# A change to a kernel

A Trainium2 kernel in Tile. Each change is traced through the code before it is run; then its result is given, and at the end why.

## The inputs

From the reference program:

~~~python
D_MODEL = 1024
BATCH = 1
SEQ = 512
DEPTH = 1
N_META = 16
D_SSD = D_MODEL
D_CONF = D_MODEL
D_MIX = D_SSD + D_CONF
SSD_HEADDIM = 64
SSD_HEADS = D_SSD // SSD_HEADDIM
SSD_GROUPS = 4
SSD_HPG = SSD_HEADS // SSD_GROUPS
SSD_STATE = 128
SSD_CONV = 4
SSD_CHUNK = 128
D_XBC = D_SSD + 2 * SSD_GROUPS * SSD_STATE
CONF_KERNEL = 31
D_IN = D_SSD + D_XBC + SSD_HEADS + 2 * D_CONF
PEER_HEADS = 8
PEER_NKEYS = 128
PEER_EXPERTS = PEER_NKEYS * PEER_NKEYS
PEER_DKEY = 256
PEER_TOPK = 16
PEER_BLOCK = 256
EPS = 1e-5
HEAD_DIM = 64
N_Q_HEADS = 8
N_KV_HEADS = 2
Q_REP = N_Q_HEADS // N_KV_HEADS
ATTN_WIDTH = N_Q_HEADS * HEAD_DIM
KV_WIDTH = N_KV_HEADS * HEAD_DIM
WINDOW = 128
ATTN_BLOCK = 128
N_GMLP_GROUPS = 8
GMLP_WIDTH = D_MODEL - ATTN_WIDTH
GMLP_GROUP_DIM = GMLP_WIDTH // N_GMLP_GROUPS
CHUNK = 128
MIX_WIDTH = ATTN_WIDTH + GMLP_WIDTH
IN_WIDTH = ATTN_WIDTH + 2 * KV_WIDTH + 2 * GMLP_WIDTH
N_EXPERTS = 32
TOP_K = 4
D_FF = D_MODEL
SWIGLU_LIMIT = 7.0
SWIGLU_ALPHA = 1.702
def setup_inputs(seed=0):
    out = dict(first_inputs(seed))
    for name, value in second_inputs(seed + 1).items():
        if name != "x":
            out[name + "_2"] = value
    return out
def setup_inputs(seed=0):
    import zlib
    import numpy as np
    out = dict(_drawn_inputs(seed))
    spreads = {}
    factors = {'ssd_conv_b': 2.778,
     'ssd_D': 10.657,
     'conf_conv_b': 3.146,
     'conf_ln_g': 2.779,
     'conf_ln_b': 5.152,
     'b_in_2': 3.62,
     'sinks_2': 49.815,
     'ln_v_g_2': 6.527,
     'ln_v_b_2': 24.121,
     'b_spatial_2': 4.153,
     'b_router_2': 4.347,
     'b_gate_2': 8.0,
     'b_up_2': 8.0,
     'b_down_2': 6.364,
     'ln2_b_2': 2.852,
     'ssd_norm_w': 2.751,
     'norm_ffn_w': 2.884,
     'b_out_2': 2.699}
    for name, (base, spread) in spreads.items():
        noise = np.random.default_rng([zlib.crc32(name.encode()), seed]).standard_normal(out[name].shape)
        drawn = base * np.exp(spread * noise) if base else spread * noise
        out[name] = __import__('jax').numpy.asarray(drawn.astype(out[name].dtype))
    for name, factor in factors.items():
        out[name] = (out[name] * factor).astype(out[name].dtype)
    return out
~~~

## The kernel

This version passes the check below. Parts that the changes do not touch are left out, as marked.

~~~python
from contextlib import ExitStack
import numpy as np
import concourse.bass as bass
import concourse.tile as tile
from concourse import mybir
F32 = mybir.dt.float32
F32R = mybir.dt.float32r
BF = mybir.dt.bfloat16
I32 = mybir.dt.int32
U32 = mybir.dt.uint32
AF = mybir.ActivationFunctionType
OP = mybir.AluOpType
# ... lines 13 to 30 left out
def layout(i):
# ... lines 32 to 37 left out
    for j in range(8):
        cols.append(np.arange(3088 + 128 * j, 3088 + 128 * (j + 1)))
        cols.append(np.arange(4112 + 128 * j, 4112 + 128 * (j + 1)))
    cols.append(np.arange(2048, 3072))
    cols.append(np.arange(1024, 2048))
# ... lines 43 to 69 left out
    for n in ("gate", "up", "down"):
# ... lines 71 to 73 left out
                              f["b_out_2"][0], f["ln1_g_2"][0], f["ln1_b_2"][0], f["ln2_g_2"][0],
                              f["ln2_b_2"][0]])[None]
    o["w_q"] = f["peer_w_query"][0].reshape(8, 128, 16, 128).transpose(2, 1, 0, 3).reshape(16, 128, 1024)
    sk = np.stack([f["peer_sub_keys_1"][0], f["peer_sub_keys_2"][0]], axis=1)
    o["sk"] = sk.transpose(3, 0, 1, 2).reshape(128, 2048)
    o["w_dn"] = f["peer_w_down"][0]
# ... lines 80 to 88 stand in the diff
YEND = 128 * NBIG + 64 * (32 - NBIG)
A_R = (5.3, 5.1, 5.3)
A_NP = 5
A_F = (0, 2, 2, 2, 1, 1, 2, 2, 1, 1, 1, 1, 1, 1, 2, 2)
class K:
    def __init__(self, tc, A):
        self.tc = tc
        self.nc = tc.nc
        self.A = A
    def pool(self, st, name, bufs=1, space=None, side=None):
# ... lines 99 to 101 left out
        return st.enter_context(self.tc.tile_pool(name=name, bufs=bufs, **kw))
    def bank(self, name="ps"):
        return self.ps.tile([128, 512], F32, name=name, tag="ps")
    def mm3(self, ps, a, b, start, stop):
        nc = self.nc
        nc.tensor.matmul(ps, a[0], b[0], start=start, stop=False)
        nc.tensor.matmul(ps, a[0], b[1], start=False, stop=False)
        nc.tensor.matmul(ps, a[1], b[0], start=False, stop=stop)
    def setup(self, st):
        self.cp = self.pool(st, "cp")
        self.sm = self.pool(st, "sm")
        self.ps = self.pool(st, "ps", bufs=8, space=bass.MemoryType.PSUM)
# ... lines 114 to 119 left out
        self.smap = dp.tile([64, 128, 2 * NT], F32, name="smap")
        self.consts()
    def consts(self):
# ... lines 123 to 127 left out
        nc.gpsimd.affine_select(self.ident, ones, pattern=[[-1, 128]], compare_op=OP.is_equal, fill=0.0,
# ... lines 129 to 134 left out
        self.identb = c.tile([128, 128], BF, name="identb")
        nc.vector.tensor_copy(self.identb, self.ident)
        self.negb = c.tile([128, 128], BF, name="negb")
# ... lines 138 to 148 left out
    def rstd(self, *args, **kw):
        for _ in self.rstd_steps(*args, **kw):
            pass
    def rstd_steps(self, out, ss, scale, pool=None):
# ... lines 153 to 158 left out
        nc.vector.tensor_scalar(v, ss, scale, EPS, op0=OP.mult, op1=OP.add)
# ... lines 160 to 163 left out
        for _ in range(3):
# ... lines 165 to 175 left out
    def phase_a(self):
        nc, tc, A, h = self.nc, self.tc, self.A, self.h
# ... lines 178 to 188 left out
        CW = {0: tuple(w0.tile([128, 8, 256], F32R, name=n, bufs=1) for n in ("cw0h", "cw0l"))}
# ... lines 190 to 199 left out
        W, HL = {}, {}
        def wload(i):
            if i < 42:
                W[i] = ip.tile([128, 1024], F32, name="wf", bufs=3)
                if i >= 40:
                    k0 = 8 + 4 * (i - 40)
                    nc.sync.dma_start(W[i].rearrange("p (k f) -> p k f", k=4), A["w_o"][:, k0:k0 + 4, :256])
                elif 16 <= i < 24:
                    n, kk = divmod(i - 16, 4)
                    nc.sync.dma_start(W[i].rearrange("p (k f) -> p k f", k=2),
                                      A["w_z"][:, 2 * kk:2 * kk + 2, n * 512:(n + 1) * 512])
                else:
                    nc.sync.dma_start(W[i], A["w_ch"][i if i < 16 else i - 8])
        def wsplit(i):
            if i < 40:
                HL[i] = self.split(ip, W.pop(i), [128, 1024], "w", bufs=3, lo_eng=nc.gpsimd)
            elif i < 42:
                ks = slice(4 * (i - 40), 4 * (i - 39))
                w = W.pop(i).rearrange("p (k f) -> p k f", k=4)
                nc.scalar.copy(CW[0][0][:, ks], w)
                nc.gpsimd.tensor_sub(CW[0][1][:, ks], w, CW[0][0][:, ks])
        with ExitStack() as s2:
# ... lines 222 to 234 left out
            for t in (1, 2, 0, 3, 4):
                _, o, n = SP5[t]
# ... lines 237 to 239 left out
                for q in range(2):
# ... lines 241 to 245 left out
                    nc.scalar.copy(ut[:, 4 * q:4 * q + 4, o:o + n], p4)
# ... lines 247 to 254 left out
            nc.scalar.copy(rs[:, :272], p[0][:, :272])
            nc.vector.tensor_copy(rs[:, 272:], p[1][:, :256])
            for k in range(8):
                u = pp.tile([128, 528], F32, name="u", bufs=2)
                nc.vector.scalar_tensor_tensor(u, ut[:, k], self.c("nmw", k), rs, op0=OP.mult, op1=OP.mult)
                nc.scalar.copy(uh[:, k], u)
                (nc.vector if k % 3 == 1 else nc.gpsimd).tensor_tensor(ul[:, k], u, uh[:, k], op=OP.subtract)
            nc.scalar.copy(wdh, wdt)
# ... lines 263 to 265 left out
        HALF = (slice(0, 272), slice(272, 528))
        NP = A_NP
        dve, pool, done, summed = [], [], set(), []
# ... lines 269 to 280 left out
        def tap():
            while dve:
                g = dve.pop(0)
# ... lines 284 to 296 left out
        def offload(n):
            while n and pool:
                c = next(pool[0], None)
                if c is None:
                    pool.pop(0)
                elif c:
# ... lines 303 to 306 left out
        def decays():
# ... lines 308 to 311 left out
            elif scal is not None and scal not in dve:
                scal = None
                cum = self.ssd_cumsum(dta)
        def chunk(i):
            hi, lo = HL.pop(i)
            ps = (self.bank("pa")[:, :272], self.bank("pb")[:, :256])
            for k in range(8):
                ks = slice(k * 128, (k + 1) * 128)
                for q in range(2):
                    self.mm3(ps[q], (hi[:, ks], lo[:, ks]), (uh[:, k, HALF[q]], ul[:, k, HALF[q]]), k == 0, k == 7)
            return ps
        def conf(j, pa, pg):
            glu = glus[j % 5]
            sg = gp.tile([128, 528], F32, name="sg", bufs=4)
            for q in range(2):
                nc.scalar.activation(sg[:, HALF[q]], pg[q], AF.Sigmoid)
# ... lines 328 to 341 left out
            def on_pool():
                a2 = gp.tile([128, 512], F32, name="acc2", bufs=1)
                for q in range(31 - NP, 31):
                    tm = a2 if q == 31 - NP else gp.tile([128, 528], F32, name="sg", bufs=4)[:, :512]
                    nc.scalar.activation(tm, glu[:, 16 + q:528 + q], AF.Copy, scale=self.cv[:, o + q:o + q + 1])
# ... lines 347 to 357 left out
                summed.append(j)
                yield 1
            dve.append(on_dve())
            pool.append(on_pool())
        def xconv(j, pc):
            pre = pres[j % 2]
            jj = j + 8 if j < 8 else j - 8
            acc = gp.tile([128, 528], F32, name="acc", bufs=2)
            o = CV["scw"][0] + 4 * jj
            for q in range(2):
                nc.scalar.copy(pre[:, 3 + HALF[q].start:3 + HALF[q].stop], pc[q])
            nc.scalar.activation(acc, pre[:, :528], AF.Identity, bias=self.c("scb", jj), scale=self.cv[:, o:o + 1])
# ... lines 370 to 373 left out
            return lambda: nc.scalar.activation(xbc[:, jj, :], acc, AF.Silu)
# ... lines 375 to 394 left out
        for n in range(2):
            pz = [self.bank("pz") for _ in range(4)]
            for kk in range(4):
# ... lines 398 to 401 left out
                hi, lo = HL.pop(i)
                for k2 in range(2):
                    k = 2 * kk + k2
                    ks = slice(k2 * 512, (k2 + 1) * 512)
                    for t in range(4):
                        ts = slice(16 + t * 128, 144 + t * 128)
# ... lines 408 to 496 left out
        XT, BT, CB, XD, XW, LL, SS, Y = {}, {}, {}, {}, {}, {}, {}, {}
        def trans(c):
            _, o, n = SP5[c]
# ... lines 500 to 532 left out
        def state(c):
            n = SP5[c][2]
            Sn = SS[c + 1] = sp.tile([128, 1024], F32, name="S", bufs=2)
            S = SS.get(c)
# ... lines 537 to 549 left out
        def ymm(c, g):
            _, o, n = SP5[c]
            L = LL.pop((c, g))
            if g == 0:
                Y[c] = sp.tile([128, 1024], F32, name="y", bufs=1)
                nc.gpsimd.tensor_mul(v3(Y[c]), v3(XT[c]), self.r("dsk")[:, :, None].to_broadcast([128, 16, 64]))
            y = Y[c]
            py = self.bank("py")
            for q in range(4):
                hs = slice((4 * g + q) * 64, (4 * g + q + 1) * 64)
# ... lines 560 to 562 left out
            gs = slice(g * 256, (g + 1) * 256)
            yo = sp.tile([128, 256], F32, name="yo", bufs=2)
            nc.vector.tensor_mul(v3(yo), v3(py[:, 256:]), ea[:, c, 4 * g:4 * g + 4][:, :, None].to_broadcast([128, 4, 64]))
            nc.vector.tensor_add(yo, yo, py[:, :256])
# ... lines 567 to 569 left out
        def gnorm(c):
            y = Y[c]
# ... lines 572 to 586 left out
        for _ in norm:
# ... lines 588 to 593 left out
        def csplit(t):
            ts = slice(t * 128, (t + 1) * 128)
            nc.scalar.copy(clh[:, :, ts], cvo[:, :, ts])
            (nc.gpsimd if t % 2 else nc.vector).tensor_tensor(cll[:, :, ts], cvo[:, :, ts], clh[:, :, ts], op=OP.subtract)
# ... lines 598 to 603 left out
        at = [0]
        def cload(i):
            if i < 28 and i not in CF:
                q, kk = 1 + i // 4, i % 4
                half, n = divmod(q, 4)
                k0 = 2 * kk if half else 8 + 2 * kk
                CF[i] = wr.tile([128, 2, 256], F32, name="cwf", bufs=3)
                nc.sync.dma_start(CF[i], A["w_o"][:, k0:k0 + 2, n * 256:(n + 1) * 256])
        def csteps(n):
            while at[0] < min(n, 28):
# ... lines 614 to 621 left out
                hi, lo = CW[q]
                ks = slice(2 * kk, 2 * kk + 2)
                cload(i)
                w = CF.pop(i)
                nc.scalar.copy(hi[:, ks], w)
                nc.gpsimd.tensor_tensor(lo[:, ks], w, hi[:, ks], op=OP.subtract)
# ... lines 628 to 633 left out
        NG, cap = [0], [24]
        def group(q, t):
            hi, lo = CW[q]
            lh, ll = (clh, cll) if q < 4 else LH
            ts = slice(t * 128, (t + 1) * 128)
            p = self.bank("po")[:, :256]
            for k in range(8):
                self.mm3(p, (lh[:, k, ts], ll[:, k, ts]), (hi[:, k], lo[:, k]), k == 0, k == 7)
            hs = h[:, t, q % 4 * 256:(q % 4 + 1) * 256]
            nc.vector.tensor_add(hs, hs, p)
            NG[0] += 1
            csteps(min(NG[0] + 3, cap[0]))
# ... lines 646 to 670 left out
        def lhs(t):
# ... lines 672 to 674 left out
            for q in range(2):
# ... lines 676 to 682 left out
                ks = slice(4 * q, 4 * q + 4)
                nc.scalar.copy(lh[:, ks], f3(x))
                nc.gpsimd.tensor_sub(ll[:, ks], f3(x), lh[:, ks])
        n = 0
        for c in range(1, 5):
            if c < 4:
                state(c)
            for g in range(4):
# ... lines 691 to 697 left out
                for _ in range(A_F[n]):
# ... lines 699 to 704 left out
        for _ in fill:
# ... lines 706 to 709 left out
        for _ in fill:
# ... lines 711 to 790 left out
    def topk(self, bpool, pool, v, ix, idx, gate, pairs=None):
# ... lines 792 to 794 left out
        B4 = [128, 8, 16, 16]
        v_4 = lambda a: a.rearrange("p (h a b) -> p h a b", h=8, a=16)
        cand = big()
        nc.vector.tensor_tensor(v_4(cand), v4[:, :, 0, :][:, :, :, None].to_broadcast(B4),
                                v4[:, :, 1, :][:, :, None, :].to_broadcast(B4), op=OP.add)
# ... lines 800 to 815 left out
        for q in range(2):
            oh = v_4(big())
            nc.vector.tensor_tensor(oh, abf[:, q][:, :, :, None].to_broadcast(B4),
                                    self.io128[:, None, None, :16].to_broadcast(B4), op=OP.is_equal)
            yield 2.2
            nc.vector.tensor_mul(oh, oh, ix4[:, :, q, :][:, :, None, :].to_broadcast(B4))
            yield 2.2
            nc.vector.tensor_reduce(e2[:, q], oh, axis=AX.X, op=OP.add)
# ... lines 824 to 839 left out
    def gate_map(self, pool, t, e2, gate):
        nc = self.nc
        pT = pool.tile([128, 3, 128], F32, name="gmT", bufs=1)
# ... lines 843 to 845 left out
        nc.scalar.copy(pT, p[:, :384].rearrange("p (q t) -> p q t", q=3))
        yield 0.0
        pend = None
        def flush(last):
            stage, q, b, oh = pend
            p = self.bank("pgm")
            for w in range(4):
                nc.tensor.matmul(p[:, w * 128:(w + 1) * 128], oh[:, 1, w], oh[:, 0, w], start=True, stop=True)
            nc.scalar.copy(stage[:, :, 4 * q:4 * q + 4].rearrange("p i t -> p t i"),
                           p.rearrange("p (t i) -> p t i", t=4))
            if q == 3:
                nc.scalar.dma_start(self.gmap[(t - NG) * 8 + b], stage.rearrange("p i t -> p (i t)"))
        for b in range(8):
            stage = pool.tile([128, 128, 16], F32, name="gst", bufs=2)
            for q in range(4):
                oh = pool.tile([128, 2, 4, 128], F32, name="oh", bufs=2)
                t0 = b * 16 + q * 4
# ... lines 863 to 871 stand in the diff
        flush(True)
    def gather_tiles(self, tiles, up):
        nc, A = self.nc, self.A
        n = len(tiles)
        seq = [("d", 0, s) for s in range(128)]
        for i in range(n):
            for j in range(32):
                seq.append(("u", i, j))
                seq += [("d", i + 1, s) for s in range(4 * j, 4 * j + 4)] if i + 1 < n else []
        todo = []
        for c, i, j in seq:
            if c == "d":
                todo.append((A["w_dn"], tiles[i][2][:, j:j + 1]))
            else:
                todo += [(A["w_up"], tiles[i][3][:, 32 * g + j:32 * g + j + 1]) for g in range(4)]
        bufs, act, aT, P = [], {}, {}, {}
        done = issued = 0
        for c, i, j in seq:
            w = 1 if c == "d" else 4
            while issued < min(len(todo), done + GB - 1):
                u = self.gup.tile([128, 1024], F32, name="gu", bufs=GB)
                nc.gpsimd.indirect_dma_start(out=u, out_offset=None, in_=todo[issued][0],
                                             in_offset=bass.IndirectOffsetOnAxis(ap=todo[issued][1], axis=0))
                bufs.append(u)
                issued += 1
            us = [bufs.pop(0) for _ in range(w)]
            done += w
            t, xn, _, _, gate = tiles[i]
            if c == "d":
                if j == 0:
                    act[i] = self.a_pool.tile([128, 128], F32, name="act", bufs=2)
                nc.vector.scalar_tensor_tensor(us[0], us[0], 1.0, xn, op0=OP.mult, op1=OP.mult,
                                               accum_out=act[i][:, j:j + 1])
                if j == 127:
                    nc.scalar.activation(act[i], act[i], AF.Gelu)
                    yield 0.0
                    nc.vector.tensor_mul(act[i], act[i], gate.rearrange("p h k -> p (h k)"))
                    p = self.bank("pgt")
                    nc.tensor.transpose(p[:, :128], act[i], self.ident)
                    aT[i] = self.a_pool.tile([128, 128], F32, name="aT", bufs=2)
                    nc.scalar.copy(aT[i], p[:, :128])
# ... lines 913 to 934 stand in the diff
                        hs = self.h[:, t, q * 512:(q + 1) * 512]
                        nc.vector.tensor_add(hs, hs, P[i][q])
            yield 1.0 * w
    def phase_b(self):
        nc, A, h = self.nc, self.A, self.h
        credit = {}
        def take(gen, budget):
            credit[gen] = credit.get(gen, 0.0) + budget
            while credit[gen] > 0:
                c = next(gen, None)
                if c is None:
# ... lines 946 to 951 left out
        with ExitStack() as st:
            st.enter_context(self.tc.manual_schedule())
            bp = self.pool(st, "bp")
            self.xst = ExitStack()
            xp = self.pool(self.xst, "xp", side="right")
            xh = self.xh = xp.tile([128, 8, 512], F32R, name="xh")
            xl = self.xl = xp.tile([128, 8, 512], F32R, name="xl")
            gup = self.gup = self.pool(self.xst, "gup", side="right")
            xg = [bp.tile([128, 1024], F32, name=f"xn{t}") for t in range(NG)]
            idx = [[bp.tile([128, 128], I32, name=f"idx{t}{q}") for q in range(2)] for t in range(NG)]
            e2 = [None] * NG + [bp.tile([128, 2, 8, 16], F32, name=f"pr{t}") for t in range(NG, 4)]
# ... lines 963 to 976 stand in the diff
                if i < len(seq):
# ... lines 978 to 986 stand in the diff
                at[0] += 1
                wload(i + 3)
                wsplit(i + 2)
                return HL.pop(i)
            s1 = ExitStack()
            sp = self.pool(s1, "b1")
# ... lines 993 to 998 stand in the diff
                qx = self.pool(s2, "qx")
                qp = self.pool(s2, "qp")
                for j in range(3):
                    wload(j)
                fw = self.row(qp, "fw")
                sk = qp.tile([128, 2048], F32, name="sk")
# ... lines 1005 to 1008 left out
                xn = xg + [qx.tile([128, 1024], F32, name="xn", bufs=2) for t in range(3 - NG)]
                def tsplit(t, q):
                    ts = slice(t * 128, (t + 1) * 128)
                    self.transpose_split(xh[:, :, ts], xl[:, :, ts], xn[t], (q,))
# ... lines 1013 to 1015 left out
                def query(j, half):
                    if j not in PQ:
                        PQ[j] = self.bank("pq")
                    hi, lo = HL[j]
                    c = slice(half * 256, half * 256 + 256)
                    for k in range(8):
                        ks = slice(k * 128, (k + 1) * 128)
                        self.mm3(PQ[j][:, c], (hi[:, ks], lo[:, ks]), (xh[:, k, c], xl[:, k, c]), k == 0, k == 7)
                def sumsq(t):
                    sq = xn[t] if t < 3 else qp.tile([128, 1024], F32, name="junk")
                    nc.scalar.activation(sq, h[:, t], AF.Square, accum_out=ss[:, t:t + 1])
                for t in range(3):
                    sumsq(t)
# ... lines 1029 to 1031 left out
                tsplit(0, 0)
                tsplit(0, 1)
                sumsq(3)
                steps = self.rstd_steps(ss[:, 2:], ss[:, 2:], 1.0 / 1024)
                for q in range(2):
                    tsplit(1, q)
                    for _ in range(5):
                        next(steps, None)
                for _ in steps:
# ... lines 1041 to 1043 left out
                xn.append(qx.tile([128, 1024], F32, name="xn", bufs=2))
                norm(3)
                for t in range(2, 4):
                    for q in range(2):
                        tsplit(t, q)
# ... lines 1049 to 1052 left out
                def first16(j):
# ... lines 1054 to 1056 left out
                    qT = QT.pop(j)
# ... lines 1058 to 1061 left out
                    nc.scalar.copy(sc, p)
                    for t in range(4):
                        self.top16(qp, sc[:, t * 128:(t + 1) * 128], tv1[t][:, j], ti1[t][:, j], 128)
                for j in range(16):
                    hi, lo = weights()
                    p = PQ.pop(j, None)
                    if p is None:
                        p = self.bank("pq")
                        for k in range(8):
                            ks = slice(k * 128, (k + 1) * 128)
                            self.mm3(p, (hi[:, ks], lo[:, ks]), (xh[:, k], xl[:, k]), k == 0, k == 7)
                    QT[j] = qp.tile([128, 512], F32, name="qT", bufs=3)
                    nc.scalar.copy(QT[j], p)
# ... lines 1075 to 1079 left out
            self.a_pool = bp
            up = None
            gat = self.gather_tiles([(t, xg[t], idx[t][0], idx[t][1], gate[t]) for t in range(NG)], lambda: up)
            side = chain(*[self.topk(rp, rp, tv1[t], ti1[t], idx[t], gate[t]) for t in range(NG)],
                         *[self.topk(rp, rp, tv1[t], ti1[t], None, gate[t], e2[t]) for t in range(NG, 4)],
                         *[self.gate_map(rp, t, e2[t], gate[t]) for t in range(NG, 4)])
            GT, ST, AA = {}, {}, {}
            v3 = lambda x: x.rearrange("p (b t) -> p b t", t=16)
            def load_g(j):
# ... lines 1089 to 1107 stand in the diff
                for k in range(8):
                    ks = slice(k * 128, (k + 1) * 128)
# ... lines 1110 to 1118 stand in the diff
                    stage = tp.tile([128, 2, NT], F32, name="sst", bufs=2)
                score(stage[:, b % 2])
                if b % 2:
                    nc.scalar.dma_start(self.smap[b // 2], stage.rearrange("p b t -> p (b t)"))
                if up is None and take(side, 3.3 if b < 12 else SR):
                    sr.close()
                    up = self.pool(sr, "up", side="right")
                if up is not None and FUSE // 8 not in GT and b > FUSE - 8:
                    load_g(FUSE // 8)
                if b >= 12:
                    take(gat, GR)
            py = self.py = [self.bank("py") for _ in range(2 * ND)]
            for b in range(FUSE, 128):
                if b % 8 == 2:
                    load_g((b // 8 + 1) % 16)
                ST[b] = tp.tile([128, 2, NT], F32, name="sst", bufs=2)[:, 0]
                score(ST[b])
                act(b)
                if b > FUSE:
# ... lines 1138 to 1145 stand in the diff
            for t in range(ND):
                up_mm(w, 127, t)
            s1.close()
            self.lw = self.row(xp, "lw")
            self.cs = self.sm.tile([128, 4], F32, name="c_ss")
# ... lines 1151 to 1158 stand in the diff
                    up_mm(w, b, t)
                take(gat, GR2)
# ... lines 1161 to 1185 stand in the diff
        nc, A = self.nc, self.A
        if i > 16:
            return
        w = self.CW[i] = self.gup.tile([128, 1024], F32, name="gu", bufs=GB)
        if 8 <= i < 13:
            nc.sync.dma_start(w, A["w_qk"][(4, 0, 1, 2, 3)[i - 8]])
        else:
            n, q = divmod(i if i < 8 else i - 5, 4)
            nc.sync.dma_start(w[:, :768].rearrange("p (k f) -> p k f", k=2),
                              A["w_vug"][:, 2 * q:2 * q + 2, n * 384:(n + 1) * 384])
    def cw_split(self, i, dst=None):
# ... lines 1197 to 1200 left out
        hi, lo = dst or (self.gup.tile([128, 1024], F32R, name="gu", bufs=GB) for _ in range(2))
        w = self.CW.pop(i)
        nc.scalar.copy(hi[:, :n], w[:, :n])
        nc.gpsimd.tensor_sub(lo[:, :n], w[:, :n], hi[:, :n])
        self.CHL[i] = hi, lo
    def weave(self, t, *other):
        s = self.cs[:, t:t + 1]
        steps = self.rstd_steps(s, s, 1.0 / 1024)
        for f, a in other:
            for n in range(2):
                next(steps, None)
                next(steps, None)
                f(a, n)
        for _ in steps:
            pass
        h = self.h[:, t]
        self.nc.vector.scalar_tensor_tensor(h, h, s, self.lw, op0=OP.mult, op1=OP.mult)
    def sumsq(self, t, junk):
        self.nc.scalar.activation(junk, self.h[:, t], AF.Square, accum_out=self.cs[:, t:t + 1])
    def tsplit(self, t, q):
        ts = slice(t * 128, (t + 1) * 128)
        self.transpose_split(self.xh[:, :, ts], self.xl[:, :, ts], self.h[:, t], (q,))
    def add_up(self, t, n):
        hs = self.h[:, t, n * 512:(n + 1) * 512]
        self.nc.vector.tensor_add(hs, hs, self.py[2 * (t - NG) + n])
    def split(self, pool, src, shape, tag, bufs=2, hi_eng=None, lo_eng=None):
        nc = self.nc
        hi = pool.tile(shape, F32R, name=tag + "h", bufs=bufs)
        lo = pool.tile(shape, F32R, name=tag + "l", bufs=bufs)
        nc.scalar.copy(hi, src)
        (lo_eng or nc.vector).tensor_tensor(lo, src, hi, op=OP.subtract)
        return hi, lo
    def transpose_split(self, hi, lo, src, parts=(0, 1)):
        nc = self.nc
        for q in parts:
# ... lines 1236 to 1240 left out
            sl = (slice(None), slice(4 * q, 4 * q + 4))
            nc.scalar.copy(hi[sl], p4)
            nc.vector.tensor_sub(lo[sl], p4, hi[sl])
    def ln_tail(self, pool, out, r, s, g, b, junk, b_eng=None):
# ... lines 1245 to 1251 left out
        nc.scalar.activation(junk, r, AF.Square, bias=nm, accum_out=rs)
        for q in range(2):
            c = slice(q * 512, (q + 1) * 512)
            nc.vector.scalar_tensor_tensor(out[:, c], r[:, c], nm, g[:, c], op0=OP.add, op1=OP.mult)
        self.rstd(rs, rs, 1.0 / 1024)
        for q in range(2):
            c = slice(q * 512, (q + 1) * 512)
            nc.vector.scalar_tensor_tensor(out[:, c], out[:, c], rs, b[:, c], op0=OP.mult, op1=OP.add)
    def phase_c(self):
        nc, A, h = self.nc, self.A, self.h
# ... lines 1262 to 1271 left out
        WO = [tuple(wo[0].tile([128, 8, 512], F32R, name=n) for n in ("c_oh0", "c_ol0"))]
# ... lines 1273 to 1275 left out
        wload, wsplit, HL = self.cw_load, self.cw_split, self.CHL
        bvug = self.row(ip, "bvug")
        sm_t = lambda: cp.tile([128, 8, 256], F32, name="c_sm", bufs=2)
        self.weave(2, (self.tsplit, 1), (self.add_up, 3))
        wsplit(3, [a.rearrange("p k f -> p (k f)") for a in WO[0]])
        self.sumsq(3, sm_t().rearrange("p a b -> p (a b)")[:, :1024])
        def vug(n):
            pv = [self.bank("pv")[:, :384] for _ in range(4)]
            def mm(q, i, t):
                hi, lo = HL[i]
                ts = slice(t * 128, (t + 1) * 128)
                for k2 in range(2):
                    k = 2 * q + k2
                    ks = slice(k2 * 384, (k2 + 1) * 384)
                    self.mm3(pv[t], (xh[:, k, ts], xl[:, k, ts]), (hi[:, ks], lo[:, ks]), k == 0, k == 7)
            if n == 0:
                for t in range(4):
                    for q in range(4):
                        mm(q, q, t)
                    if t == 0:
                        self.weave(3, (self.tsplit, 2))
                    if t == 1:
                        self.tsplit(3, 0)
                        self.tsplit(3, 1)
                    if t < 2:
                        wload(4 + t)
            else:
                for q in range(4):
# ... lines 1304 to 1308 left out
                    del HL[i]
                    yield
            for t in range(4):
                for dst, c0, c1 in ((g, 0, 512), (u, 512, 1024), (v, 1024, 1152)):
                    a, b = max(c0, n * 384), min(c1, (n + 1) * 384)
                    if a < b:
                        nc.vector.tensor_add(dst[:, t, a - c0:b - c0], pv[t][:, a - n * 384:b - n * 384], bvug[:, a:b])
        def qk(j):
# ... lines 1317 to 1319 left out
            hi, lo = HL.pop(i)
            p = self.bank("pq")
            for k in range(8):
                ks = slice(k * 128, (k + 1) * 128)
                self.mm3(p, (hi[:, ks], lo[:, ks]), (xh[:, k], xl[:, k]), k == 0, k == 7)
            nc.scalar.activation(qT[:, j], p, AF.Identity, bias=bq[:, j:j + 1], scale=1.0 if j == 4 else 0.125)
        def wout(n, k):
            w = cp.tile([128, 512], F32, name="c_of", bufs=4)
            nc.sync.dma_start(w, A["w_o2"][:, k, n * 512:(n + 1) * 512])
            nc.scalar.copy(WO[n][0][:, k], w)
# ... lines 1330 to 1337 left out
        for _ in vug(0):
# ... lines 1339 to 1343 left out
        for i in range(4):
            del HL[i]
# ... lines 1346 to 1352 left out
        for _ in vug(1):
# ... lines 1354 to 1385 left out
        def attn_s(t):
            ts = slice(t * 128, (t + 1) * 128)
            k0 = 128 if t == 0 else 0
            ks = slice((t - 1) * 128 + k0, (t + 1) * 128)
            mx = MX[t] = cp.tile([128, 4, 8], F32, name="c_mx", bufs=2)
            PP = {}
            for j0 in (0, 2):
                for q in range(2):
                    PP[j0, q] = self.bank("psc").rearrange("p (j k) -> p j k", j=2)
                for j in range(2):
                    for q in range(2):
                        qs = slice(q * 64, (q + 1) * 64)
                        p = PP[j0, q][:, j]
                        nc.tensor.matmul(p[:, k0:], qT[qs, j0 + j, ts], qT[qs, 4, ks], start=True, stop=False)
# ... lines 1400 to 1427 left out
        def attn_b(t):
            mh, ml = mix[t] = tuple(rp.tile([128, 8, 128], F32R, name=n, bufs=2) for n in ("c_mh", "c_ml"))
            sm = SM.pop(t)
# ... lines 1431 to 1433 left out
            PT = {}
            def tr(i):
                j0, q = grp[i]
                pt = self.bank("ptp").rearrange("p (j b k) -> p j b k", j=2, b=2)
                pT = PT[i] = cp.tile([128, 2, 2, 128], F32, name="c_pT", bufs=2)
# ... lines 1439 to 1441 left out
                nc.scalar.copy(pT[:, :, b0:], pt[:, :, b0:])
            def pv(i):
                j0, q = grp[i]
                pT = PT.pop(i)
                for j in range(2):
                    for b in range(b0, 2):
                        nc.tensor.matmul(po[q * 64:(q + 1) * 64, (j0 + j) * 128:(j0 + j + 1) * 128],
                                         v[:, t - 1 + b, q * 64:(q + 1) * 64], pT[:, j, b],
# ... lines 1450 to 1456 left out
            nc.scalar.copy(mh[:, :4], p4)
            nc.vector.tensor_sub(ml[:, :4], p4, mh[:, :4])
        SG = {}
        def sgu_a(t):
            g3 = lambda a: a.rearrange("p (g d) -> p g d", d=64)
            p = self.bank("pg")
# ... lines 1463 to 1468 left out
        def sgu_b(t):
            mh, ml = mix[t]
            sq = SG.pop(t)
# ... lines 1472 to 1475 left out
            nc.scalar.copy(mh[:, 4:], p4)
            nc.vector.tensor_sub(ml[:, 4:], p4, mh[:, 4:])
        R = {}
        def outp(t, n):
# ... lines 1480 to 1483 left out
            ns = slice(n * 512, (n + 1) * 512)
# ... lines 1485 to 1489 left out
        def ln(t):
            r, s = R.pop(t)
            junk = rp.tile([128, 1024], BF, name="c_junk", bufs=1)
# ... lines 1493 to 1516 left out
        WO.append(tuple(op.tile([128, 8, 512], F32R, name=n) for n in ("c_oh1", "c_ol1")))
# ... lines 1518 to 1593 left out
    def open_weights(self):
# ... lines 1595 to 1603 left out
        seq = []
# ... lines 1605 to 1663 left out
    def route_init(self, st):
# ... lines 1665 to 1676 left out
        self.oh = c.tile([128, 4, 32], F32, name="oh_e")
# ... lines 1678 to 1699 left out
    def route(self, cp, t):
        nc = self.nc
        hT = []
        for q in range(2):
            pt = self.bank("pt")
            hT.append(cp.tile([128, 4, 128], F32, name="r_hT", bufs=2))
# ... lines 1706 to 1732 left out
        slot = cp.tile([128, 32], F32, name="r_slot", bufs=2)
# ... lines 1734 to 1757 left out
    def rank_experts(self, mp, selr, selg, selu):
        nc, pos, cnt = self.nc, self.pos, self.cnt
        scr = mp.tile([128, 1024], F32, name="m_hid", bufs=1)
        T = scr.rearrange("p (e f) -> p e f", f=32)
        B3 = [128, 32, 32]
# ... lines 1763 to 1780 left out
    def dispatch(self, mp):
        nc, pos, cnt = self.nc, self.pos, self.cnt
        a, b, c0, c2 = self.cv, self.zero, self.em[0], self.em[2]
        cap, nov, ovb, base = (b[:, 32 * q:32 * q + 32] for q in range(4))
        eq, d1, d2, tmp = (c2[:, 32 * q:32 * q + 32] for q in range(4))
        own = c0[:, 112:128].rearrange("p (c e) -> p c e", e=4)
        sg = a[:, 0:128].rearrange("p (c e) -> p c e", e=32)
        B3, B4 = [128, 32, 32], [128, 4, 32]
        nc.vector.tensor_scalar(eq, pos, 2.0, None, op0=OP.is_equal)
        nc.vector.tensor_scalar(cap, pos, float(NBIG), -64.0, op0=OP.is_ge, op1=OP.mult)
        nc.vector.scalar_tensor_tensor(cap, eq, float(XCAP), cap, op0=OP.mult, op1=OP.add)
# ... lines 1792 to 1799 left out
        T = scr.rearrange("p (e f) -> p e f", f=32)
        io = self.io32
# ... lines 1802 to 1808 left out
        U, W = T[:1], self.em[1][:1]
# ... lines 1810 to 1813 left out
        I = scr2.rearrange("p (e f) -> p e f", f=32)[:1]
# ... lines 1815 to 1820 left out
        nc.vector.tensor_tensor(U, U, I, op=OP.mult)
# ... lines 1822 to 1825 left out
        nc.vector.tensor_reduce(V, I, axis=AX.X, op=OP.add)
# ... lines 1827 to 1884 left out
        ps = []
# ... lines 1886 to 1890 left out
    def combine(self, ps, parts, t, s):
# ... lines 1892 to 1895 left out
        for n in range(2):
            ns = slice(n * 512, (n + 1) * 512)
# ... lines 1898 to 1902 left out
    def last_stat(self, t, s, o):
        nc = self.nc
        hs = self.h[:, t]
        nc.scalar.activation(o, hs, AF.Square, bias=s[:, 0:1], accum_out=s[:, 1:2])
# ... lines 1907 to 1909 left out
        nc.scalar.activation(o, hs, AF.Identity, bias=s[:, 0:1], scale=s[:, 1:2])
    def last_tile(self, out, t, s, o, w, g, b):
        nc = self.nc
        hs = self.h[:, t]
        nc.scalar.activation(o, hs, AF.Square, bias=s[:, 0:1], accum_out=s[:, 1:2])
# ... lines 1915 to 1932 left out
        nc.vector.tensor_scalar(pg, pg, 7.0, None, op0=OP.min)
        nc.scalar.activation(sg, pg, AF.Sigmoid, scale=1.702)
        nc.vector.tensor_scalar(out, pu, 7.0, -7.0, op0=OP.min, op1=OP.max)
        nc.vector.scalar_tensor_tensor(out, out, 1.0, pg, op0=OP.add, op1=OP.mult)
        nc.vector.tensor_mul(out, out, sg)
    def phase_d(self, out):
        nc, A, h, tc = self.nc, self.A, self.h, self.tc
        with ExitStack() as st:
# ... lines 1941 to 1947 left out
            P = {"gate": 0, "up": 64, "down": 0}
# ... lines 1949 to 1952 left out
            S = {}
# ... lines 1954 to 2004 left out
            def mm(ps, x, wh, wl, q, last):
                for k2 in range(2):
                    k = 2 * q + k2
                    for n in range(2):
                        ns = slice(n * 512, (n + 1) * 512)
# ... lines 2010 to 2060 left out
            def rest():
# ... lines 2062 to 2083 left out
            def bank(name):
                tb.append(tb.pop(0))
                return tb[-1]
# ... lines 2087 to 2096 left out
            for i in range(N):
# ... lines 2098 to 2105 left out
                def up(mid):
                    U = gemm(x, "up", i, mid)
# ... lines 2108 to 2177 left out
    def overflow(self, mp, xs, gather, mm, s, out):
        nc, A, tc = self.nc, self.A, self.tc
        ds = bass.ds
        n = nc.values_load(self.nblk[0:1, 0:1], min_val=0, max_val=32)
        with tc.For_i(0, n, 1) as i:
# ... lines 2183 to 2188 left out
            def biased(m, x):
# ... lines 2190 to 2201 left out
                for n in range(2):
                    ns = slice(n * 512, (n + 1) * 512)
# ... lines 2204 to 2208 left out
            for n in range(2):
                ns = slice(n * 512, (n + 1) * 512)
# ... lines 2211 to 2243 left out
    A = {n: nc.dram_tensor(f"in_{n}_dram", a.shape, mybir.dt.from_np(a.dtype), kind="ExternalInput").ap()
         for n, a in arrays.items()}
# ... lines 2246 to 2250 left out
~~~

## The check

Each version is built for the chip and then run in the instruction-level simulator with its race detector on. The run must end, and the outputs must be finite and agree with the reference within bounds. A version can fail by a data race, a semaphore race, a deadlock, NaN or inf, wrong values, a read of memory that it has not written, or a refusal by the build. The simulator fills memory that was never written with NaN and refuses most reads of bytes that still belong to an earlier tile. Tile gives a tile its slot at its first write; tiles of one tag take their slots in the order in which the code first writes them, while other ready work may be reordered; a deadlock over slots is found when the kernel is built. The race detector takes semaphore waits and drains, with what follows from them, as order. Queue order serves between TensorE's matmuls and transposes, except in the row-tile case below; on another engine it does not order a compute instruction's write after an earlier compute instruction's read, whatever the distance. It also counts as data races, when nothing orders them, two engines on one PSUM bank and 32-partition quadrant, reads included; two matmuls from different row tiles of one tiling mode into one bank and quadrant; and two Pool instructions in which different Q7 cores both read or both write the same 16 partitions, the cores being counted from each operand's start partition. A wait on an engine's compute instruction covers its earlier compute instructions. Most reads of SBUF or PSUM bytes last written under another tensor's name are refused, padding included.

## Change 1, to the kernel above

~~~diff
--- before.py
+++ after.py
@@ -80,9 +80,9 @@
     o["w_dT"] = f["peer_w_down"][0].reshape(128, 128, 8, 128).transpose(0, 3, 2, 1).reshape(128, 128, 1024)
     o["w_up"] = f["peer_w_up"][0]
     return {k: np.ascontiguousarray(v) for k, v in o.items()}
-SR, GR, GR2 = 3.6, 0.9, 4.2
-FUSE, GF = 72, 2.8
-NG, GB = 2, 8
+SR, GR, GR2 = 4.0, 0.8, 1.4
+FUSE, GF = 88, 2.0
+NG, GB = 1, 8
 ND = 4 - NG
 NT = 128 * ND
 D0, NBIG, XCAP, WAHEAD = 2, 16, 64, 3
@@ -863,9 +863,8 @@
                 B4 = [128, 2, 4, 128]
                 nc.vector.tensor_tensor(oh, self.io128[:, None, None, :].to_broadcast(B4),
                                         pT[:, :2, t0:t0 + 4][:, :, :, None].to_broadcast(B4), op=OP.is_equal)
-                for w in range(4):
-                    nc.scalar.activation(oh[:, 0, w], oh[:, 0, w], AF.Identity, scale=pT[:, 2, t0 + w:t0 + w + 1])
-                yield 1.45
+                nc.vector.tensor_mul(oh[:, 0], oh[:, 0], pT[:, 2, t0:t0 + 4][:, :, None].to_broadcast([128, 4, 128]))
+                yield 1.9
                 if pend is not None:
                     flush(False)
                 pend = (stage, q, b, oh)
@@ -913,22 +912,16 @@
             else:
                 up_pool = up()
                 if j == 0:
-                    if i == 0:
-                        self.eq = up_pool.tile([128, 32, 32], F32, name="eq")
-                        io = self.io128[:, :32]
-                        B3 = [128, 32, 32]
-                        nc.vector.tensor_tensor(self.eq, io[:, None, :].to_broadcast(B3),
-                                                io[:, :, None].to_broadcast(B3), op=OP.is_equal)
                     P[i] = [self.bank("pg") for _ in range(2)]
-                if j % 8 == 0:
-                    M = up_pool.tile([128, 4, 8, 32], F32, name="am", bufs=2)
-                    B4 = [128, 4, 8, 32]
-                    a4 = aT[i].rearrange("p (g j) -> p g j", j=32)[:, :, j:j + 8]
+                if j % 4 == 0:
+                    M = up_pool.tile([128, 4, 4, 32], F32, name="am", bufs=2)
+                    B4 = [128, 4, 4, 32]
+                    a4 = aT[i].rearrange("p (g j) -> p g j", j=32)[:, :, j:j + 4]
                     nc.vector.tensor_tensor(M, a4[:, :, :, None].to_broadcast(B4),
-                                            self.eq[:, j:j + 8][:, None].to_broadcast(B4), op=OP.mult)
+                                            self.eq[:, j:j + 4][:, None].to_broadcast(B4), op=OP.mult)
                 for q in range(2):
                     for g in range(4):
-                        nc.tensor.matmul(P[i][q][32 * g:32 * g + 32], M[:, g, j % 8],
+                        nc.tensor.matmul(P[i][q][32 * g:32 * g + 32], M[:, g, j % 4],
                                          us[g][:, q * 512:(q + 1) * 512], start=(j == 0), stop=(j == 31))
                 if j == 31:
                     for q in range(2):
@@ -963,14 +956,10 @@
             gate = [bp.tile([128, 8, 16], F32, name=f"gate{t}") for t in range(4)]
             W, HL = {}, {}
             seq = [A["w_q"][j] for j in range(16)] + [A["w_dT"][b] for b in range(FUSE)]
-            plain = set()
             ups = [A["w_up"][b * 128:(b + 1) * 128] for b in range(128)]
             for b in range(FUSE, 129):
                 seq += [A["w_dT"][b]] if b < 128 else []
-                if b > FUSE:
-                    plain.add(len(seq))
-                    seq.append(ups[b - 1])
-            plain.update(range(len(seq), len(seq) + FUSE))
+                seq += [ups[b - 1]] if b > FUSE else []
             seq += ups[:FUSE]
             at = [0]
             def wload(i):
@@ -978,9 +967,7 @@
                     W[i] = bp.tile([128, 1024], F32, name="wf", bufs=4)
                     nc.sync.dma_start(W[i], seq[i])
             def wsplit(i):
-                if i in plain:
-                    HL[i] = W.pop(i)
-                elif i < len(seq):
+                if i < len(seq):
                     HL[i] = self.split(bp, W.pop(i), [128, 1024], "ws", bufs=3, lo_eng=nc.gpsimd)
             def weights():
                 i = at[0]
@@ -993,6 +980,9 @@
             self.io128 = sp.tile([128, 128], F32, name="io128")
             nc.gpsimd.iota(self.io128, pattern=[[1, 128]], base=0, channel_multiplier=0,
                            allow_small_or_imprecise_dtypes=True)
+            self.eq = bp.tile([128, 32, 32], BF, name="eq")
+            io, B3 = self.io128[:, :32], [128, 32, 32]
+            nc.vector.tensor_tensor(self.eq, io[:, None, :].to_broadcast(B3), io[:, :, None].to_broadcast(B3), op=OP.is_equal)
             tv1 = [sp.tile([128, 16, 16], F32, name=f"tv1_{t}") for t in range(4)]
             ti1 = [sp.tile([128, 16, 16], U32, name=f"ti1_{t}") for t in range(4)]
             with ExitStack() as s2:
@@ -1089,19 +1079,18 @@
                 GT[j] = up.tile([128, 8 * ND, 128], F32, name="G", bufs=2)
                 nc.sync.dma_start(GT[j], self.gmap[:, :, j * 128:j * 128 + 128].rearrange("b p f -> p b f"))
             def load_s(j):
-                if j < FUSE // 4:
-                    S = up.tile([128, 2, 2, NT], F32, name="S", bufs=3)
-                    for q in range(4):
-                        ST[4 * j + q] = S[:, q // 2, q % 2]
-                    nc.sync.dma_start(S.rearrange("p b c t -> p b (c t)"),
-                                      self.smap[2 * j:2 * j + 2].rearrange("b p f -> p b f"))
+                if j < FUSE // 2:
+                    S = up.tile([128, 2, NT], F32, name="S", bufs=3)
+                    for q in range(2):
+                        ST[2 * j + q] = S[:, q]
+                    nc.sync.dma_start(S.rearrange("p b t -> p (b t)"), self.smap[j])
             def ua(b):
-                a = up.tile([128, NT], F32, name="ua", bufs=4)
+                a = up.tile([128, NT], F32, name="ua", bufs=2)
                 j = b % 8
                 nc.vector.tensor_mul(v3(a), v3(ST.pop(b)), GT[b // 8][:, :, j * 16:(j + 1) * 16])
                 return a
             def act(b):
-                AA[b] = ua(b)
+                AA[b] = self.split(up, ua(b), [128, NT], "ua", bufs=3)
             def score(dst):
                 hi, lo = weights()
                 p = self.bank("pS")[:, :NT]
@@ -1110,9 +1099,11 @@
                     self.mm3(p, (hi[:, ks], lo[:, ks]), (xh[:, k, 128 * NG:], xl[:, k, 128 * NG:]), k == 0, k == 7)
                 nc.scalar.activation(dst, p, AF.Gelu)
             def up_mm(w, b, t):
-                a = AA[b][:, t * 128:(t + 1) * 128]
+                (hi, lo), (ah, al) = w, AA[b]
+                ts = slice(t * 128, (t + 1) * 128)
                 for n in range(2):
-                    nc.tensor.matmul(py[2 * t + n], a, w[:, n * 512:(n + 1) * 512], start=(b == FUSE), stop=(b == FUSE - 1))
+                    ns = slice(n * 512, (n + 1) * 512)
+                    self.mm3(py[2 * t + n], (ah[:, ts], al[:, ts]), (hi[:, ns], lo[:, ns]), b == FUSE, b == FUSE - 1)
             stage = None
             for b in range(FUSE):
                 if b % 2 == 0:
@@ -1138,8 +1129,8 @@
                     w = weights()
                     for t in range(ND):
                         up_mm(w, b - 1, t)
-                if b in (118, 122, 126):
-                    load_s((b - 118) // 4)
+                if b in (122, 124, 126):
+                    load_s((b - 122) // 2)
                 take(gat, GF)
             act(0)
             w = weights()
@@ -1151,8 +1142,8 @@
             for b in range(FUSE - 3):
                 if b % 8 == 2 and b // 8 + 1 < FUSE // 8:
                     load_g(b // 8 + 1)
-                if b % 4 == 0 and b:
-                    load_s(b // 4 + 2)
+                if b % 2 == 0 and b:
+                    load_s(b // 2 + 2)
                 w = weights()
                 act(b + 1)
                 for t in range(ND):
@@ -1161,25 +1152,27 @@
             lw = [weights() for _ in range(3)]
             take(gat, 1e9)
             junk = lambda: up.tile([128, 8 * ND, 128], F32, name="G", bufs=2).rearrange("p a b -> p (a b)")[:, :1024]
-            for b in (FUSE - 2, FUSE - 1):
-                act(b)
+            rest = [(b, ua(b)) for b in (FUSE - 2, FUSE - 1)]
+            for b, a in rest:
+                AA[b] = self.split(up, a, [128, NT], "ua", bufs=3)
             self.sumsq(0, junk())
-            self.sumsq(1, junk())
             def last(t):
                 for q in range(3):
                     up_mm(lw[q], FUSE - 3 + q, t)
             self.CW, self.CHL = {}, {}
             for i in range(4):
                 self.cw_load(i)
+            self.weave(0)
             last(0)
-            self.weave(0)
             self.cw_split(0)
-            self.add_up(2, 0)
-            self.add_up(2, 1)
-            self.sumsq(2, junk())
-            self.weave(1, (self.tsplit, 0))
+            self.add_up(1, 0)
+            self.add_up(1, 1)
+            self.sumsq(1, junk())
             self.cw_split(1)
             last(1)
+            self.weave(1, (self.add_up, 2), (self.tsplit, 0))
+            last(2)
+            self.sumsq(2, junk())
             self.cw_split(2)
             sr.close()
     def cw_load(self, i):
~~~

### Trace

1. The hunks, in order.
- Constants: FUSE 72→88, NG 2→1, so ND 2→3 and NT 256→384. GR is now 0.8, GF 2.0 and GR2 1.4.
- `gate_map`: four ScalarE scalings become one VectorE multiply on `oh[:, 0]`.
- `gather_tiles`: `self.eq` moves out, and `am` becomes [128,4,4,32] with index `j % 4`.
- `phase_b` streams: `plain` goes, so every weight is split through `wsh`/`wsl`.
- `eq` is a BF tile in `bp`, written after `io128`.
- `load_s`: two blocks per load instead of four. `ua` gets two buffers, and `act` adds `uah`/`ual` with three each.
- `up_mm`: one matmul becomes `mm3` into `py[2 * t + n]`.
- `load_s` calls move to b = 122, 124, 126, then every even b after 0.
- Tail: `rest`, the order of `weave`/`last`/`add_up`/`sumsq`, and a new `last(2)`.

2. `gate_map` multiply. `oh[:, 0]` is [128,4,128]. `pT[:, 2, t0:t0 + 4][:, :, None]` broadcasts to the same shape. Both are SBUF fp32 from partition 0, and each of the four columns gets its own scale as before. The output replaces its own input element for element. `tensor_tensor` on VectorE takes two SBUF inputs in one quadrant, so it is legal. This closes.

3. `eq` and `am`. `iota` writes `io128`, then the VectorE compare writes all of `eq` under that name before any gather step. Ones and zeros are exact in bf16. At j = 0, 4, ..., 28, M reads `aT` columns 32g+j..32g+j+3 for each of the four g, and `eq` rows j..j+3. The trip j = 31 uses M made at 28, index 3. Output rows 32g..32g+31 lie in four column tiles with K = 128, so there is one row tile. Values and indices agree.

4. Weight stream. For b = 88 the sequence adds `w_dT[88]`. For b = 89 it adds `w_dT[89]`, `ups[88]`. At b = 128 only `ups[127]` is added, then `ups[0..87]`. The loop takes score(b), then the weights for b-1. After the loop, `act(0)` and `weights()` take `ups[127]`. The third loop takes `ups[0]` onward, and the three `lw` take `ups[85..87]`. A call at i pops i while i+1 and i+2 hold the other two slots of three. Does `lw` holding three starve a split? `wsplit` stops at `len(seq)`, so no fourth tile is asked for.

5. `load_s`. Loads 0, 1, 2 cover blocks 0..5 in three slots. At b = 2, load 3 reuses slot 0. Blocks 0 and 1 were read by `act(0)` and by `act(1)` at b = 0. A middle trip, b = 40, loads 22, whose slot held load 19 (blocks 38, 39), and block 39 was read at b = 38. The last, j = 43, is loaded at b = 82, and j = 44 fails `j < FUSE // 2`. `smap` holds `b // 2` from 0 to 43. This closes.

6. `ua`, `uah`, `ual`. In the tail AA[85], AA[86], AA[87] need three slots. AA[84] was last used at b = 84 and earlier ones before it. `rest` makes two `ua` tiles for two slots. In the accumulation, `start` is b == 88 on the first of the three products and `stop` is b == 87 on the last, one group per whole bank.

7. Tail. `last(t)` finishes `py[2t]` and `py[2t+1]`. `add_up(1)` reads py 0, 1 after `last(0)`, `add_up(2)` reads py 2, 3 after `last(1)`, and `phase_c` adds 3 from py 4, 5 after `last(2)`. `tsplit` wants a bank after py 0, 1 are read. The values are complete.

8. PSUM slots. The pool is `bufs=8`, every `bank()` has the tag `ps`, and the Trainium skill's PSUM page gives eight banks of 2 KiB per partition. `py` is `2 * ND` = 6 tiles, first written at b = 89 and read only in the tail or `phase_c`. `P[i]` is 2 more, written from j = 0 and read at j = 31. Each `score` wants one for `pS`. Does any `score` run while both `py` and `P` are live? That depends on when the gather reaches its `u` steps.

9. The budget. With one tile, `seq` is 128 `d` steps at 1.0, then 32 `u` steps at 4.0. The first loop takes 0.8 for b = 12..87: 76 × 0.8 = 60.8, so 61 steps are done and credit is -0.2. Each trip from b = 88 adds 2.0. Before b = 121 there are 33 trips: 60.8 + 66 = 126.8, so 127 `d` steps. At b = 121 the total is 128.8: the 128th runs, leaving 0.8 above zero, so `while credit[gen] > 0` calls again and `u` with j = 0 runs. The body of `take` is partly left out, but its printed head and the yields fix this count if it subtracts what is yielded.

10. What is held after b = 121? `py` 6 plus `P[0]` 2 makes 8 of 8. The `pgt` bank and the earlier `pS` are free again. At b = 122, `score` asks `self.bank("pS")` and writes it with 24 matmuls. The remaining `u` cost is 31 × 4 = 124, while b = 122..127 give only 12. So j = 31, the last use of `P`, is issued far into the third loop, and the `py` reads come later still. The six scores of b = 122..127 all need a ninth slot.

11. Could later `u` work move ahead of that score? It needs no `ps` slot itself, so free reordering might drain `P`. But the block opens `self.tc.manual_schedule()`, whose name points to the written order, and the matmuls of j = 1..31 come behind the blocked one on TensorE. For contrast, the former ND = 2 gives 4 + 2 + 1 = 7 banks, which fits.

12. Weighing. Indices, stream order, operands and tail values close. The slot count does not: nine `ps` tiles must be live from b = 122 in written order. That makes a cycle in which `pS` waits for a release that is issued after it. Space in SBUF cannot be summed from the printed lines. The forecast is a slot deadlock, found while the kernel is built; the remaining doubt is whether the scheduler may pull the gather's matmuls forward.

Verdict before the run: it deadlocks (chance of passing: 23 in 100).

### Result

The version deadlocked.

~~~text
DeadlockException: Deadlock detected!
Tile pS_13024 (needed by I-13025, InstMatmult from kernel.py::107) is waiting for a slot of tag 'ps' of pool 'ps' (bufs=8); all of that tag's slots are held by pg_13003, pg_13004, py_10526, py_10527, py_10528, py_10529, py_10530, py_10531.
Tile wf_13170 (needed by I-13171, InstDMACopy from kernel.py::968) is waiting for a slot of tag 'wf' (without tag= or offset=, a tile's tag is its name) of pool 'bp' (bufs=4); all of that tag's slots are held by wf_13018, wf_13056, wf_13083, wf_13121.
If the tiles on a line above must be live at the same time, raise bufs= for their tag or give some of them another tag.
  line 2240, in kernel: with tile.TileContext(nc) as tc:
~~~

## Trying a fix

Steps 8 to 10 found it: `pS_13024` is the ninth `ps` tile while `py_10526` to `py_10531` and `pg_13003`, `pg_13004` hold all eight slots. The waiting `wf_13170` likely only follows from the blocked scores. A repair must keep `P[0]` unborn until `score(ST[127])` is issued, and `GF` sets that date.

~~~diff
--- before.py
+++ after.py
@@ -82,5 +82,5 @@
     return {k: np.ascontiguousarray(v) for k, v in o.items()}
 SR, GR, GR2 = 4.0, 0.8, 1.4
-FUSE, GF = 88, 2.0
+FUSE, GF = 88, 1.6
 NG, GB = 1, 8
 ND = 4 - NG
~~~

The first loop gives 60.8 and 40 trips at 1.6 give 64, so 124.8 is spent after b = 127, below the 128 `d` steps. `P[0]` then first appears in the third loop, where 6 + 2 banks fit and no `pS` is asked for. The transpose bank `pgt` is copied out before `P`. The shift leaves some `u` steps to `take(gat, 1e9)`, which still drains them before the tail. Risks are unprinted SBUF totals and a fault hidden later in the tail. Chance of passing: 85 in 100.

The patched version passed the check.

The pass bears out the slot count and the date. The patch cures the fault: `score` for b = 127 comes at 60.8 + 39 × 1.6 = 123.2, below 128. "must keep `P[0]` unborn" is too strong, since fewer `pg` or `py` tiles live at once would also do. It gives up overlap: 12 of the gather's 256 is left to `take(gat, 1e9)`. The count assumes `take`'s left-out lines, and the patched version was not run on a chip.

## Why change 1 failed

The deciding rule comes from `bufs=8` on the `ps` pool and the one tag that every `bank()` shares: at most eight such tiles may be live, and in written order a matmul that wants a ninth cannot wait for a release that depends on matmuls written after it. Before the change `ND` was 2, so `py` held four slots, and `P` and a `pS` fitted beside it at whatever trip the gather reached its `u` steps.

On a chip. The build stops while the instructions are being ordered, so no program exists and nothing reaches a chip.

The trace in hindsight. The forecast was right, and its cause is the reported one. Steps 8 to 10 decided it and hold. Step 9 rested on the left-out rest of `take`; the message does not print b, but it shows the pair of `pg` tiles made shortly before the blocked `pS`. The patched version changes only the rate, and its pass fits that count. Step 11 guessed from the name `manual_schedule()`; the result settles that later gather work did not free the slots. The doubt about SBUF space in step 12 is settled by the pass of the patched version, which also bears out the tail as step 7 traced it.

To carry over. When a change enlarges a long-lived group of PSUM tiles under one tag, add up every tile of that tag live at once, including those held by an interleaved generator across the main loop's next request, and compare with `bufs`. Where the generator is paced by a budget, recount the trip at which it first takes its tiles.
